# A change to a kernel

A Trainium2 kernel in raw Bass. Each change is traced through the code before it is run; then its result is given, and at the end why.

## The inputs

From the reference program:

~~~python
D_MODEL = 1024
BATCH = 1
SEQ = 1024
DEPTH = 1
N_MIXERS = 3
RMS_EPS = 1e-6
BLOCK = 128
NEG = -1e30
SWA_HEAD_DIM = 64
SWA_HEADS = D_MODEL // SWA_HEAD_DIM
SWA_KV_HEADS = SWA_HEADS // 8
SWA_GROUP = SWA_HEADS // SWA_KV_HEADS
WINDOW = 128
SB_HEAD_DIM = 64
SB_HEADS = D_MODEL // SB_HEAD_DIM
RET_QK_DIM = 256
RET_HEADS = D_MODEL // RET_QK_DIM
RET_V_DIM = 2 * RET_QK_DIM
D_FF = 4 * D_MODEL
N_A = len(range(0, DEPTH, N_MIXERS))
N_B = len(range(1, DEPTH, N_MIXERS))
N_C = len(range(2, DEPTH, N_MIXERS))
GRID_W = 64
CTX_LEN = 256
MLA_HEADS = 8
QK_NOPE = 64
QK_ROPE = 32
QK_DIM = QK_NOPE + QK_ROPE
V_DIM = 64
Q_LORA = 384
KV_LORA = 256
ROPE_THETA = 10000.0
Q_BLOCK = 128
F_GROUPS = 4
F_GROUP_DIM = 128
D_F = F_GROUPS * F_GROUP_DIM
OFF_Q = 0
OFF_KV = OFF_Q + Q_LORA
OFF_KPE = OFF_KV + KV_LORA
OFF_F = OFF_KPE + QK_ROPE
OFF_GA = OFF_F + D_F
OFF_GB = OFF_GA + D_MODEL
N_IN = OFF_GB + D_MODEL
N_EXPERTS = 16
D_EXPERT = 512
CAPACITY_FACTOR = 2
EPS = 1e-6
def setup_inputs(seed=0):
    out = dict(first_inputs(seed))
    for name, value in second_inputs(seed + 1).items():
        if name != "x":
            out[name + "_2"] = value
    return out
def setup_inputs(seed=0):
    import zlib
    import numpy as np
    out = dict(_drawn_inputs(seed))
    spreads = {}
    factors = {'attn_norm': 5.4,
     'mlp_norm': 3.021,
     'final_norm': 2.885,
     'swa_sinks': 2.858,
     'ctx_2': 8.0,
     'c_ctx_2': 8.0,
     'b_mod_2': 4.457,
     'norm1_g_2': 8.0,
     'q_a_norm_g_2': 8.0,
     'kv_a_norm_g_2': 8.0,
     'w_q_up_2': 4.603,
     'q_norm_g_2': 8.0,
     'k_norm_g_2': 8.0,
     'norm2_g_2': 8.0}
    for name, (base, spread) in spreads.items():
        noise = np.random.default_rng([zlib.crc32(name.encode()), seed]).standard_normal(out[name].shape)
        drawn = base * np.exp(spread * noise) if base else spread * noise
        out[name] = __import__('jax').numpy.asarray(drawn.astype(out[name].dtype))
    for name, factor in factors.items():
        out[name] = (out[name] * factor).astype(out[name].dtype)
    return out
~~~

## The kernel

This version passes the check below. Parts that the changes do not touch are left out, as marked.

~~~python
from contextlib import ExitStack
import numpy as np
import concourse.bass as bass
from concourse import mybir
F32 = mybir.dt.float32
F32R = mybir.dt.float32r
U32 = mybir.dt.uint32
ALU = mybir.AluOpType
ACT = mybir.ActivationFunctionType
AX = mybir.AxisListType
P = 128
T = 1024
TC = 256
TA = T + TC
EPS = 1e-6
KB = 1024
MLA_SCALE = 96.0 ** -0.5
O_CONST = 0
O_RING = 7 * KB
N_RAW, N_HL = 3, 4
O_HL = O_RING + N_RAW * 4 * KB
O_X = O_HL + N_HL * 8 * KB
O_U = O_X + 32 * KB
O_V = O_U + 64 * KB
ARENA = O_V + 60 * KB
class Eng:
    def __init__(self, e):
        self.e, self.met = e, {}
    def wait_ge(self, sem, value):
        if self.met.get(id(sem), 0) < value:
            self.met[id(sem)] = value
            self.e.wait_ge(sem, value)
class Steps:
    def __init__(self, sem):
        self.sem, self.value, self.taken = sem, {}, 0
    def plan(self, *steps):
        for s in steps:
            assert s not in self.value, s
            self.value[s] = len(self.value) + 1
# ... lines 40 to 43 left out
    def one(self, *step):
        self.taken += 1
        assert self.value[step] == self.taken, (step, self.value[step], self.taken)
        return self.sem, 1
class Loads:
    def __init__(self, sem):
        self.sem = sem
    def at(self, n):
        return self.sem, 16 * n
class Stage:
    def __init__(self, sem, name, pool=True):
        self.pe, self.act, self.dve = (Steps(sem(f"{name}_{e}")) for e in ("products", "act", "dve"))
        self.pool = Steps(sem(f"{name}_pool")) if pool else None
def build(nc, A, out):
    ctx = ExitStack()
    with ctx:
        _program(nc, A, out, ctx)
# ... lines 61 to 66 left out
def _program(nc, A, out, ctx):
    def sem(name):
        return ctx.enter_context(nc.semaphore(name))
    base = (nc.sbuf_base + 31) // 32 * 32
    ctx.enter_context(nc.sbuf_tensor("arena", [P, ARENA // 4], F32))
    psum = ctx.enter_context(nc.psum_tensor("psum", [P, 8, 512], F32))
    def at(name, shape, off, dt=F32):
        return nc.alloc_sbuf_tensor_at(name, [P] + list(shape), dt, offset=base + off)
    def pair(name, shape, off_hi, off_lo):
        return at(name + "_hi", shape, off_hi, F32R), at(name + "_lo", shape, off_lo, F32R)
    def bank(b, lo=0, hi=512):
        return psum[:, b, lo:hi]
    def two(b, c0=0, c1=1024):
        return psum[:, b:b + 2, :].rearrange("p b n -> p (b n)")[:, c0:c1]
    def half(i):
        return slice(512 * i, 512 * i + 512)
    ident = at("ident", [128], O_CONST)
    ones = at("ones", [128], O_CONST + 512)
    vec = at("vec", [128], O_CONST + 1024)
    mod = at("mod", [64], O_CONST + 1536)
    gq = at("gq", [96], O_CONST + 2048)
    gk = at("gk", [96], O_CONST + 2048 + 384)
    rope = at("rope", [8, 64], O_CONST + 3072)
    small = at("small", [128], O_CONST + 5120)
    st = at("st", [4, 16], O_CONST + 5632)
    modb = at("modb", [64], O_CONST + 5888)
    G1, G2, GF = vec[:, 0:8], vec[:, 8:16], vec[:, 16:24]
    N1, N2 = vec[:, 24:32], vec[:, 32:40]
    GQA, GKVA = vec[:, 40:43], vec[:, 43:45]
# ... lines 96 to 98 left out
    INV1024, INV384, INV256 = vec[:, 113:114], vec[:, 114:115], vec[:, 115:116]
# ... lines 100 to 105 left out
    def next_banks(n=1, but=()):
        b = turn[0]
        while b + n > 8 or set(but) & set(range(b, b + n)):
# ... lines 109 to 119 left out
    class Tile:
        def __init__(self, name, i, width, done):
            self.name, self.i, self.width, self.done = name, i, width, done
# ... lines 123 to 128 left out
    def tile(name, i, done, width=1024):
        tiles.append(Tile(name, i, width, done))
        return len(tiles) - 1
    def place_tiles(ring, first_ring, few, n_few):
        assert n_few % few == 0
        slot_last, place_last, count = {}, {}, {}
        for t, x in enumerate(tiles):
            x.slot = t % N_RAW if t < first_ring else ring[(t - first_ring) % len(ring)]
            x.place = t % few if t < n_few else (t - n_few) % N_HL
            x.raw_before, x.place_before = slot_last.get(x.slot), place_last.get(x.place)
            x.load = count[x.slot] = count.get(x.slot, 0) + 1
            slot_last[x.slot], place_last[x.place] = t, t
    def load_tile(sp, t):
# ... lines 142 to 144 left out
        for mark in (w_raw_free[x.slot] or ()) if x.load == 1 else ():
            sp.wait_ge(*mark)
        sp.e.dma_start(w_raw[x.slot][:, 0:x.width], A[x.name][x.i]).then_inc(w_in[x.slot].sem, 16)
    made = {"hi": 0, "lo": 0}
    resume_at = {}
    def make_hi(act, upto):
        while made["hi"] <= min(upto, len(tiles) - 1):
            x = tiles[made["hi"]]
            act.wait_ge(*w_in[x.slot].at(x.load))
# ... lines 154 to 157 left out
            act.e.activation(w_hl[x.place][0][:, 0:x.width], w_raw[x.slot][:, 0:x.width], ACT.Copy).then_inc(w_hi, 1)
            made["hi"] += 1
    def make_lo(dve, upto):
        while made["lo"] <= min(upto, len(tiles) - 1):
            x = tiles[made["lo"]]
            dve.wait_ge(w_hi, made["lo"] + 1)
            hi, lo = w_hl[x.place]
            dve.e.tensor_tensor(lo[:, 0:x.width], w_raw[x.slot][:, 0:x.width], f(hi[:, 0:x.width]),
                                ALU.subtract).then_inc(w_lo, 1)
            made["lo"] += 1
    def use(pe, t):
        pe.wait_ge(w_lo, t + 1)
        return w_hl[tiles[t].place]
    def cols(w, k, n):
        return w[0][:, k * n:(k + 1) * n], w[1][:, k * n:(k + 1) * n]
# ... lines 173 to 181 stand in the diff
        def plan_banks(self, but=()):
            self.b = next_banks(self.banks, but)
        def buf(self, k):
            return self.sq[1 + k % (len(self.sq) - 1) if k else 0][:, 0:self.w]
        def square(self, act, k, x, *marks):
            for mark in marks:
                act.wait_ge(*mark)
            before = k - (len(self.sq) - 1)
            if before > 0:
                act.wait_ge(*self.s.dve(self.name, "add", before))
            scale = 1.0 if self.scale is None else self.scale[:, k:k + 1]
            act.e.activation(self.buf(k), x, ACT.Square, scale=scale).then_inc(*self.s.act.one(self.name, "sq", k))
        def add(self, dve, k):
            dve.wait_ge(*self.s.act(self.name, "sq", k))
# ... lines 196 to 199 left out
        def sums(self, pe):
            claim(pe, self.b_sum)
            last = (self.s.dve(self.name, "add", self.n - 1) if self.n > 1 else self.s.act(self.name, "sq", 0))
            pe.wait_ge(*last)
            for tb in range(self.nb):
                m = pe.e.matmul(psum[:, self.b_sum, tb:tb + 1], self.sq[0][:, tb * P:(tb + 1) * P], self.inv,
                                start=tb == 0, stop=tb == self.nb - 1, skip_group_check=True)
            m.then_inc(*self.s.pe.one(self.name, "sum"))
            hand_over(self.b_sum, 1, self.s.act(self.name, "sd"))
        def root(self, act, *marks):
# ... lines 210 to 221 stand in the diff
            dve.e.tensor_tensor(dg[:, 0:self.nb, :], ident_rows(self.nb), by_block(r, self.nb),
                                ALU.mult).then_inc(*self.s.dve.one(self.name, "dg"))
        def rows(self, pe, dg):
            claim(pe, self.b, self.banks)
            pe.wait_ge(*self.s.dve(self.name, "dg"))
            for i in range(self.banks):
                w = min(4, self.nb - 4 * i)
                m = pe.e.matmul(psum[:, self.b + i, 0:w * P], ones[:],
                                dg[:, 4 * i:4 * i + w, :].rearrange("p a b -> p (a b)"), start=True, stop=True)
            m.then_inc(*self.s.pe.one(self.name, "row"))
        def row(self):
            return psum[:, self.b:self.b + self.banks, :].rearrange("p b n -> p (b n)")[:, 0:self.w]
        def plan_steps(self):
            self.s.act.plan(*[(self.name, "sq", k) for k in range(self.n)])
            self.s.dve.plan(*[(self.name, "add", k) for k in range(1, self.n)])
            self.plan_end()
        def plan_end(self):
            self.s.act.plan((self.name, "sd"))
            self.s.dve.plan((self.name, "rs"), (self.name, "dg"))
            self.s.pe.plan((self.name, "sum"), (self.name, "row"))
    class Apply:
        def __init__(self, name, nm, gain, src, dst, n=8, shift=None):
            self.name, self.nm, self.gain, self.src, self.dst, self.n, self.shift = name, nm, gain, src, dst, n, shift
            s = nm.s
            for k in range(n + 1):
                if k < n:
                    s.dve.plan((name, "t", k))
                if k and not self.of_pool(k - 1):
                    s.dve.plan((name, "lo", k - 1))
            s.act.plan(*[(name, "hi", k) for k in range(n)])
            if s.pool:
                s.pool.plan(*[(name, "lo", k) for k in range(n) if self.of_pool(k)])
        def of_pool(self, k):
            return self.shift is None and k % 3 == 1 and self.nm.s.pool is not None
        def done(self, k):
            return (self.nm.s.pool if self.of_pool(k) else self.nm.s.dve)(self.name, "lo", k)
        def tmp(self, k):
            return tmp[k % 2][:, 0:self.nm.w]
        def on_dve(self, dve, x_marks, *marks):
            s = self.nm.s
            dve.wait_ge(*s.pe(self.nm.name, "row"))
            for mark in marks:
                dve.wait_ge(*mark)
            for k in range(self.n + 1):
                if k < self.n:
# ... lines 267 to 270 left out
                    dve.e.scalar_tensor_tensor(self.tmp(k), self.src(k), self.gain[:, k:k + 1], self.nm.row(),
# ... lines 272 to 274 left out
        def lo(self, eng, k):
            s, (hi, lo) = self.nm.s, self.dst(k)
# ... lines 277 to 280 left out
        def on_act(self, act, *marks):
            s = self.nm.s
            for mark in marks:
                act.wait_ge(*mark)
            for k in range(self.n):
                act.wait_ge(*s.dve(self.name, "t", k))
                hi = self.dst(k)[0]
# ... lines 288 to 292 left out
        def on_pool(self, pool):
            for k in range(self.n):
                if self.of_pool(k):
                    self.lo(pool, k).then_inc(*self.nm.s.pool.one(self.name, "lo", k))
    X = at("X", [8, 1024], O_X)
    x_in = [Loads(sem(f"x_in{i}")) for i in range(4)]
    sq = [at(f"sq{i}", [1024], O_V + (48 + 4 * i) * KB) for i in range(3)]
    dg = at("dg", [8, P], O_V + 56 * KB)
# ... lines 301 to 304 left out
    R = [at(f"R{i}", [1024], O_X + (16 + 4 * i) * KB) for i in range(2)]
    si = Stage(sem, "in")
    nm1 = Norm("n1", si, 8, sq, INV1024)
    nm1.plan_banks()
    nm1.plan_steps()
    u1 = Apply("u", nm1, G1, lambda k: X[:, k, :], lambda k: ch(U, k))
# ... lines 311 to 316 left out
    def in_sp(sp):
        for i in range(4):
            sp.e.dma_start(X[:, 2 * i:2 * i + 2, :], A["xT"][:, 2 * i:2 * i + 2, :]).then_inc(x_in[i].sem, 16)
    def in_pool(pool):
        for dst, src in ((ident, "ident"), (ones, "ones"), (vec, "vec"), (gq, "gq"), (gk, "gk"), (rope, "rope")):
            pool.e.dma_start(dst[:], A[src]).then_inc(consts.sem, 16)
        u1.on_pool(pool)
    def in_act(act):
# ... lines 325 to 327 left out
        nm1.root(act)
        u1.on_act(act)
    def in_dve(dve):
        for k in range(1, 8):
            nm1.add(dve, k)
        make_lo(dve, T_V)
        nm1.diag(dve, dg)
# ... lines 335 to 338 left out
    def in_pe(pe):
        pe.wait_ge(*consts.at(6))
        nm1.sums(pe)
        nm1.rows(pe, dg)
# ... lines 343 to 346 left out
        for k in range(8):
            pe.wait_ge(*u1.done(k))
            for i in range(2):
                mk = mm3(pe.e, bank(kv_b[i]), cols(wk, k, 128), ch(U, k, 512 * i, 512 * i + 512), k == 0, k == 7)
            if k == 7:
                mk.then_inc(*si.pe.one("k"))
            for i in range(2):
                mv = mm3(pe.e, bank(kv_b[2 + i]), cols(wv, k, 128), ch(U, k, 512 * i, 512 * i + 512), k == 0, k == 7)
# ... lines 355 to 360 left out
    EX = [at(f"EX{z}", [8, 2, 256], O_X + 16 * z * KB) for z in range(2)]
# ... lines 362 to 370 left out
    B_T, B_O = vt_b, (kv_b[2], kv_b[3])
# ... lines 372 to 451 left out
    def v_blocks(i, x):
        src = bank(B_T[i]).rearrange("p (n h d) -> p n h d", n=4, h=2)
# ... lines 454 to 456 left out
    def swa_pool(pool):
        for z in range(2):
            pool.wait_ge(*si.dve("u", "t", 7))
            pool.e.dma_start(bS[z][:], A["bias"][z]).then_inc(bias_in[z].sem, 16)
# ... lines 461 to 464 left out
        for j in range(-1, 6):
# ... lines 466 to 471 left out
            if j + 3 < 8:
                pool.wait_ge(*sw.dve("max", j + 1, 7, 1))
                pool.e.dma_start(bS[(j + 3) % 2][:], A["bias"][j + 3]).then_inc(bias_in[(j + 3) % 2].sem, 16)
# ... lines 475 to 484 left out
    def spill(pool, j, i):
        for x, o in enumerate((Ohi, Olo)):
            pool.e.dma_start(A["os"][x, j, :, half(i)].bitcast(F32R), o[:, half(i)]).then_inc(spill_out[i].sem, 16)
    def reload(pool, j):
        for x in range(2):
            pool.e.dma_start(O1[x][:, j, :], A["os"][x, j].bitcast(F32R)).then_inc(spill_in[j // 5].sem, 16)
    def swa_act(act):
# ... lines 492 to 519 left out
        for i in range(2):
            src, d = v_blocks(i, 0)
            act.wait_ge(*sw.pe("vt", i))
            act.wait_ge(*sw.dve("vz0", 0))
            act.e.activation(d, src, ACT.Copy).then_inc(*sw.act.one("vh", i))
# ... lines 525 to 573 left out
    def swa_dve(dve):
# ... lines 575 to 602 left out
        for i in range(2):
            dve.wait_ge(*sw.act("vh", i))
            dve.wait_ge(*sw.dve("vz0", 1))
            src, d0 = v_blocks(i, 0)
            dve.e.tensor_tensor(v_blocks(i, 1)[1], src, f(d0), ALU.subtract).then_inc(*sw.dve.one("vl", i))
        make_lo(dve, T_Q[1])
        queries(0, 1)
        for j in range(-1, 9):
            for s in range(8):
# ... lines 612 to 655 left out
                if s == 0 and now:
                    dve.wait_ge(*sw.act("sink", j))
                    dve.e.tensor_tensor(sink_e, sink_e, ssum(j), ALU.add).then_inc(*sw.dve.one("sum", j))
                    dve.wait_ge(*sw.dve("sum", j))
                    if j:
                        dve.wait_ge(*sw.act("wide", j - 1))
                    dve.e.reciprocal(rden, sink_e).then_inc(*sw.dve.one("inverse", j))
# ... lines 663 to 787 left out
    def so_pool(pool):
        for i in range(4):
            pool.wait_ge(*sw.pe("turn", 6 + i // 2, 7))
            pool.e.dma_start(X[:, 2 * i:2 * i + 2, :], A["xT"][:, 2 * i:2 * i + 2, :]).then_inc(xr_in[i].sem, 16)
# ... lines 792 to 886 left out
    def row_load(pool, who):
        if who:
            pool.wait_ge(*ml.dve("mod", 95))
        else:
            pool.wait_ge(*so.pe("n2", "sum"))
        pool.e.dma_start(srow[:], A[("c_b", "cc_b")[who]]).then_inc(srow_in.sem, 16)
    def mod_load(pool, n):
        if n < 128:
            if n > 1:
                pool.wait_ge(*ml.dve("mod", n - 2))
            else:
                pool.wait_ge(*so.pe("n2", "sum"))
            pool.e.dma_start(mraw[n % 2][:], A["w_mod"][mod_jobs[n][1]]).then_inc(mraw_in[n % 2].sem, 16)
# ... lines 900 to 904 left out
    def mod_step(dve, n):
        who, i = mod_jobs[n]
# ... lines 907 to 909 left out
        dst = (modb if i % 2 else mod)[:, c:c + 1]
        dve.e.tensor_tensor_reduce(mraw[n % 2][:], mraw[n % 2][:], srow[:, half(i % 2)], 1.0, 0.0, ALU.mult, ALU.add,
                                   dst).then_inc(*ml.dve.one("mod", n))
# ... lines 913 to 1033 left out
    def final_pe(pe):
# ... lines 1035 to 1043 left out
        for y, (b, g) in enumerate(((f_rb, dg), (f_rb1, dgg))):
            claim(pe, b, 2)
            pe.wait_ge(*fn.dve("dg", y))
# ... lines 1047 to 1052 left out
    def final_act(act):
        act.wait_ge(*fn.pe("sums"))
        act.e.activation(s1, psum[:, fs_b, 0:8], ACT.Sqrt, bias=EPSV).then_inc(*fn.act.one("sd", 1))
        act.wait_ge(*fn.dve("ms", 1))
        act.e.activation(s2, ms, ACT.Sqrt, bias=EPSV).then_inc(*fn.act.one("sd", 2))
# ... lines 1058 to 1061 left out
    def final_dve(dve):
# ... lines 1063 to 1073 left out
        dve.wait_ge(*fn.act("sd", 1))
        e.reciprocal(r1, s1).then_inc(*fn.dve.one("r1"))
        dve.wait_ge(*fn.dve("r1"))
        e.tensor_tensor(ms, psum[:, fs_b, 8:16], r1, ALU.mult).then_inc(*fn.dve.one("ms", 0))
        dve.wait_ge(*fn.dve("ms", 0))
        e.tensor_tensor(ms, ms, r1, ALU.mult).then_inc(*fn.dve.one("ms", 1))
        dve.wait_ge(*fn.act("sd", 2))
        e.reciprocal(r2, s2).then_inc(*fn.dve.one("r2"))
# ... lines 1082 to 1084 left out
        for y, (g, r) in enumerate(((dg, r12), (dgg, r1))):
            e.tensor_tensor(g[:], ident_rows(8), by_block(r, 8), ALU.mult).then_inc(*fn.dve.one("dg", y))
# ... lines 1087 to 1133 left out
    def four_pool(pool):
        pool.wait_ge(*fn.pe("sums"))
        pool.e.dma_start(cdr[:], A["dft_c"]).then_inc(cd_in.sem, 16)
        for k in range(8):
            pool.wait_ge(*fo.dve("x1", k))
            pool.e.dma_start(A["x1s"][:, k, :], X[:, k, :]).then_inc(x1_out[k // 2].sem, 16)
# ... lines 1140 to 1186 left out
    def four_pe(pe):
# ... lines 1188 to 1191 left out
        for k in range(8):
            pe.wait_ge(*fn.dve("lo", k))
            for g in range(2):
                for i in range(2):
                    m = mm3(pe.e, bank(f_b[g, i]), cols(ws[g], k, 128), ch(U, k, 512 * i, 512 * i + 512),
# ... lines 1197 to 1202 left out
        for g in range(4):
            if g > 1:
                w = use(pe, T_F[g])
                for i in range(2):
                    b = f_b[g, i]
                    claim(pe, b)
                    for k in range(8):
                        m = mm3(pe.e, bank(b), cols(w, k, 128), ch(U, k, 512 * i, 512 * i + 512), k == 0, k == 7)
# ... lines 1211 to 1247 left out
    for j in range(8):
        if j == 1:
            nc_ = Norm("nc", gb, 8, csq, INV1024, width=TC)
            nc_.plan_banks()
            nc_.plan_steps()
            for k in range(8):
                gb.dve.plan(("ct", k))
                gb.act.plan(("ch", k))
# ... lines 1256 to 1265 left out
    def gates_b_pool(pool):
        pool.wait_ge(*fo.pe("dft", 15))
        pool.e.dma_start(cT[:], A["ctxT"]).then_inc(ctx_in.sem, 16)
        for j in range(8):
            pool.wait_ge(*gb.dve("fo", j, 1))
            pool.e.dma_start(A["ts"][j], tsb[j % 2][:]).then_inc(ts_out[j % 2].sem, 16)
    def gates_b_act(act):
        for j in range(8):
            if j == 1:
                for k in range(8):
                    nc_.square(act, k, cT[:, k, :], ctx_in.at(1))
                nc_.root(act)
                for k in range(8):
                    act.wait_ge(*gb.dve("ct", k))
                    act.e.activation(HC[0][:, k, :], ctmp[k % 2][:], ACT.Identity,
                                     bias=CSH1[:, k:k + 1]).then_inc(*gb.act.one("ch", k))
# ... lines 1282 to 1289 left out
    def gates_b_dve(dve):
        for j in range(8):
            if j == 1:
                for k in range(1, 8):
                    nc_.add(dve, k)
                nc_.diag(dve, cdg)
                dve.wait_ge(*gb.pe("nc", "row"))
                for k in range(8):
# ... lines 1298 to 1301 left out
                    dve.wait_ge(*gb.act("ch", k))
                    dve.e.scalar_tensor_tensor(HC[1][:, k, :], ctmp[k % 2][:], CSH1[:, k:k + 1], f(HC[0][:, k, :]),
                                               ALU.add, ALU.subtract).then_inc(*gb.dve.one("cl", k))
            make_lo(dve, T_FO[j] + 3)
# ... lines 1306 to 1312 left out
    def gates_b_pe(pe):
        for j in range(8):
            if j == 1:
                nc_.sums(pe)
                nc_.rows(pe, cdg)
                hand_over(nc_.b, 1, gb.dve("ct", 7))
            w = use(pe, T_GB[j])
            for i in range(2):
                b = gb_b[j, i]
                claim(pe, b)
                for k in range(8):
                    m = mm3(pe.e, bank(b), cols(w, k, 128), ch(U, k, 512 * i, 512 * i + 512), k == 0, k == 7)
# ... lines 1325 to 1327 left out
            for i in range(2):
                b = fo_b[j, i]
                claim(pe, b)
                for g in range(4):
                    pe.wait_ge(*fo.dve("y", g, i))
                    m = mm3(pe.e, bank(b), cols(w, g, 128), ch(Y, g, 512 * i, 512 * i + 512), g == 0, g == 3)
                m.then_inc(*gb.pe.one("fo", j, i))
                hand_over(b, 1, gb.dve("fo", j, i))
    cqr = at("cqr", [3, 1024], O_X)
    ckr = at("ckr", [2, TA], O_X + 12 * KB)
    kpe = at("kpe", [10, 32], O_X + 30 * KB)
    kpT = at("kpT", [TA], O_V)
    cq = pair("cq", [3, 1024], O_V + 32 * KB, O_V + 44 * KB)
    ck = pair("ck", [2, TA], O_V + 8 * KB, O_V + 18 * KB)
# ... lines 1342 to 1348 stand in the diff
    la_b, kp_b, ga_b = {}, {}, {}
    T_QA, T_KVA, T_GA = [], [], []
    for k in range(3):
        for i in range(2):
            la_b["q", k, i] = next_banks()
            la.pe.plan(("q", k, i))
            la.dve.plan(("q", k, i))
        la.act.plan(("nq", "sq", k))
        if k:
            la.dve.plan(("nq", "add", k))
        T_QA.append(tile("w_qa", k, la.pe("q", k, 1)))
    n_q = Norm("nq", la, 3, sq3, INV384)
    class Norm1(Norm):
        def buf(self, k):
            return self.sq[0][:, 0:self.w]
        def square(self, act, k, x, *marks):
            for mark in marks:
                act.wait_ge(*mark)
            if k:
                act.wait_ge(*self.s.pe(self.name, "part", k - 1))
            act.e.activation(self.buf(k), x, ACT.Square).then_inc(*self.s.act.one(self.name, "sq", k))
        def part(self, pe, k):
            if k == 0:
                claim(pe, self.b_sum)
            pe.wait_ge(*self.s.act(self.name, "sq", k))
            for tb in range(self.nb):
                m = pe.e.matmul(psum[:, self.b_sum, tb:tb + 1], self.sq[0][:, tb * P:(tb + 1) * P], self.inv,
                                start=k == 0 and tb == 0, stop=k == self.n - 1 and tb == self.nb - 1,
                                skip_group_check=True)
            m.then_inc(*self.s.pe.one(self.name, ("part", "sum")[k == self.n - 1], *([] if k == self.n - 1 else [k])))
# ... lines 1379 to 1385 stand in the diff
            la_b["k", k, i] = next_banks(1, held)
            la.pe.plan(("k", k, i))
            la.dve.plan(("k", k, i))
        la.act.plan(("nk", "sq", k), ("ncc", "sq", k))
        la.pe.plan(*([("nk", "part", 0), ("ncc", "part", 0)] if k == 0 else [("nk", "sum"), ("ncc", "sum")]))
        T_KVA.append(tile("w_kva", k, la.pe("k", k, 2)))
    for i in range(3):
        kp_b[i] = next_banks(1, held)
        la.pe.plan(("kp", i))
        la.act.plan(("kp", i))
    T_KPE = tile("w_kpe", 0, la.pe("kp", 2), 256)
# ... lines 1397 to 1426 stand in the diff
        if j == 1:
            return [la.pe("nk", "sum")]
        if j in (2, 3):
            return [ga_out[0].at(1) if j == 2 else a_c.done(0), a_c.done(1)]
        return [a_c.done(0), a_c.done(1)] if j == 4 else [ga_out[ga_slot(j)].at((j - 3) // 2)]
    def ga_act(act, j):
        make_hi(act, min(T_GA[j] + 3, T_VUP))
        for mark in ga_before(j):
            act.wait_ge(*mark)
        for i in range(2):
# ... lines 1437 to 1442 stand in the diff
            b = ga_b[j, i]
            claim(pe, b)
            for k in range(8):
                m = mm3(pe.e, bank(b), cols(w, k, 128), ch(U, k, 512 * i, 512 * i + 512), k == 0, k == 7)
            m.then_inc(*la.pe.one("ga", j, i))
            hand_over(b, 1, la.act("ga", j, i))
    def latent_pe(pe):
        for k in range(3):
            w = use(pe, T_QA[k])
            for i in range(2):
                b = la_b["q", k, i]
                claim(pe, b)
                for kc in range(8):
                    m = mm3(pe.e, bank(b), cols(w, kc, 128), ch(U, kc, 512 * i, 512 * i + 512), kc == 0, kc == 7)
                m.then_inc(*la.pe.one("q", k, i))
                hand_over(b, 1, la.dve("q", k, i))
        for k in range(2):
            w = use(pe, T_KVA[k])
            for i in range(3):
                b = la_b["k", k, i]
                claim(pe, b)
                for kc in range(8):
                    if i < 2:
                        m = mm3(pe.e, bank(b), cols(w, kc, 128), ch(U, kc, 512 * i, 512 * i + 512), kc == 0, kc == 7)
                    else:
                        pe.wait_ge(*gb.dve("cl", kc))
                        m = mm3(pe.e, bank(b, 0, 256), cols(w, kc, 128), ch(HC, kc, 0, 256), kc == 0, kc == 7)
                m.then_inc(*la.pe.one("k", k, i))
                hand_over(b, 1, la.dve("k", k, i))
            n_k.part(pe, k)
            n_c.part(pe, k)
        w = use(pe, T_KPE)
        for i, (src, c0, n) in enumerate(((U, 0, 512), (U, 512, 512), (HC, 0, 256))):
            b = kp_b[i]
            claim(pe, b)
            for kc in range(8):
                m = mm3(pe.e, psum[0:32, b, 0:n], cols(w, kc, 32), ch(src, kc, c0, c0 + n), kc == 0, kc == 7)
            m.then_inc(*la.pe.one("kp", i))
            hand_over(b, 1, la.act("kp", i))
        claim(pe, kt_b)
        for i in range(3):
            pe.wait_ge(*la.act("kp", i))
        for n in range(10):
            m = pe.e.transpose(psum[:, kt_b, 32 * n:32 * n + 32], kpT[0:32, n * P:n * P + P], ident[0:32, 0:32])
# ... lines 1487 to 1499 stand in the diff
            make_hi(act, T_QA[k] + 3)
            n_q.square(act, k, cqr[:, k, :], la.dve("q", k, 1))
        for k in range(2):
            make_hi(act, T_KVA[k] + 3)
            n_k.square(act, k, ckr[:, k, 0:T], la.dve("k", k, 2))
            n_c.square(act, k, ckr[:, k, T:TA], la.dve("nq", "add", 2))
        make_hi(act, T_KPE + 3)
        for i, n in enumerate((512, 512, 256)):
            act.wait_ge(*la.pe("kp", i))
# ... lines 1509 to 1522 stand in the diff
            make_lo(dve, T_QA[k] + 3)
            for i in range(2):
                dve.wait_ge(*la.pe("q", k, i))
                dve.wait_ge(*gb.pe("fo", 7, 1))
                dve.e.tensor_copy(cqr[:, k, half(i)], bank(la_b["q", k, i])).then_inc(*la.dve.one("q", k, i))
            if k:
                n_q.add(dve, k)
        for k in range(2):
            make_lo(dve, T_KVA[k] + 3)
            for i in range(3):
                w = (512, 512, 256)[i]
                dve.wait_ge(*la.pe("k", k, i))
                dve.e.tensor_copy(ckr[:, k, 512 * i:512 * i + w], bank(la_b["k", k, i], 0, w)).then_inc(
                    *la.dve.one("k", k, i))
        make_lo(dve, T_KPE + 3)
# ... lines 1538 to 1555 stand in the diff
    rot = at("rot", [256], O_V + 58 * KB)
    ss = small[:, 0:80]
    rs8 = at("rs8", [80], O_V + 59 * KB)
    VV = at("VV", [10, 8, P], O_U, F32R)
    vq = VV[:].rearrange("p n (c b) (a d) -> p n c (b a) d", c=4, a=2)
    hd = Stage(sem, "heads")
# ... lines 1562 to 1575 left out
    hd.dve.plan(("gq",))
    for who, nb in (("q", 8), ("k", 10)):
        hd.act.plan(*[("sq" + who, n) for n in range(nb)], ("sd" + who,))
        hd.dve.plan(*[("ss" + who, n) for n in range(nb)], ("rs" + who,))
        for n in range(nb):
            hd.dve.plan(("r" + who, n), ("g" + who, n))
            if n < 8:
                hd.pool.plan(*[(x + who, n) for x in ("rot0", "rot1", "cos", "sum")])
    for j in range(3, 8):
        plan_ga(j)
# ... lines 1586 to 1590 left out
    T_VUP = tile("w_vup", 0, hd.pe("v", 9))
    def q_done(n):
        return hd.pool("sumq", n)
    def k_done(n):
        return hd.pool("sumk", n) if n < 8 else hd.dve("gk", n)
    def heads_pe(pe):
        for i3 in range(3):
            w = use(pe, T_QUP[i3])
            for k in range(3):
                pe.wait_ge(*a_q.done(k))
            for n2 in range(4):
                b = q_b[i3, n2]
                claim(pe, b)
                for i in range(2):
                    n = 2 * n2 + i
                    for k in range(3):
                        m = mm3(pe.e, bank(b, 256 * i, 256 * i + 256), ch(cq, k, n * P, n * P + P), cols(w, k, 256),
# ... lines 1608 to 1611 left out
        for x in (a_k, a_c):
            for k in range(2):
                pe.wait_ge(*x.done(k))
        for n in range(10):
            b = k_b[n]
            claim(pe, b)
            for k in range(2):
                m = mm3(pe.e, bank(b), ch(ck, k, n * P, n * P + P), cols(w, k, 512), k == 0, k == 1)
            m.then_inc(*hd.pe.one("k", n))
            hand_over(b, 1, (hd.act if n % 2 else hd.dve)("k", n))
        for j in range(3, 8):
            ga_pe(pe, j)
        w = use(pe, T_VUP)
        for n in range(10):
            b = v_b[n]
            claim(pe, b)
            for k in range(2):
                m = mm3(pe.e, bank(b), ch(ck, k, n * P, n * P + P), cols(w, k, 512), k == 0, k == 1)
            m.then_inc(*hd.pe.one("v", n))
            hand_over(b, 1, hd.dve("v", n))
    def q_copy(i3, n2):
        return (Q[:, 2 * n2:2 * n2 + 2, 256 * i3:256 * i3 + 256],
                bank(q_b[i3, n2]).rearrange("p (a c) -> p a c", a=2))
    def k_copy(n):
        return (K_[:, n, :].rearrange("p (h d) -> p h d", h=8)[:, :, 0:64],
# ... lines 1637 to 1640 left out
    def squares(act, D, who, nb):
        for n in range(nb):
# ... lines 1643 to 1652 left out
            else:
                act.wait_ge(*ga_out[0].at(2))
            act.e.activation(sA[n % 2][:], D[:, n, :], ACT.Square).then_inc(*hd.act.one("sq" + who, n))
        act.wait_ge(*hd.dve("ss" + who, nb - 1))
        if who == "k":
            act.wait_ge(*hd.dve("rq", 7))
        act.e.activation(rs8[:, 0:8 * nb], ss[:, 0:8 * nb], ACT.Sqrt, bias=EPSV, scale=1.0 / 96).then_inc(
            *hd.act.one("sd" + who))
    def heads_act(act):
# ... lines 1662 to 1665 left out
                act.wait_ge(*hd.pe("q", i3, n2))
                act.e.activation(d, s, ACT.Copy).then_inc(*hd.act.one("q", i3, n2))
        make_hi(act, T_KUP + 3)
        for n in range(1, 10, 2):
            d, s = k_copy(n)
            act.wait_ge(*hd.pe("k", n))
# ... lines 1672 to 1685 stand in the diff
                dve.wait_ge(*hd.act("sdq"))
            dve.e.tensor_reduce(ss[:, 8 * n:8 * n + 8], sA[n % 2][:].rearrange("p (h d) -> p h d", h=8), AX.X,
                                ALU.add).then_inc(*hd.dve.one("ss" + who, n))
        dve.wait_ge(*hd.act("sd" + who))
        dve.e.reciprocal(rs8[:, 0:8 * nb], rs8[:, 0:8 * nb]).then_inc(*hd.dve.one("rs" + who))
        dve.wait_ge(*hd.dve("rs" + who))
        dve.wait_ge(*hd.dve("gq"))
        for n in range(nb):
            Dn = D[:, n, :].rearrange("p (h d) -> p h d", h=8)
            dve.e.tensor_tensor(Dn, Dn, rs8[:, 8 * n:8 * n + 8].unsqueeze(2).to_broadcast([P, 8, 96]),
                                ALU.mult).then_inc(*hd.dve.one("r" + who, n))
# ... lines 1697 to 1702 stand in the diff
            for n2 in (0, 2):
                d, s = q_copy(i3, n2)
                dve.wait_ge(*hd.pe("q", i3, n2))
                dve.e.tensor_copy(d, s).then_inc(*hd.dve.one("q", i3, n2))
        make_lo(dve, T_KUP + 3)
        for n in range(0, 10, 2):
            d, s = k_copy(n)
            dve.wait_ge(*hd.pe("k", n))
# ... lines 1711 to 1720 stand in the diff
            dve.e.tensor_tensor(d, s, f(v_copy(n, 0)[0]), ALU.subtract).then_inc(*hd.dve.one("v", n))
    def rotate(pool, D, who, n):
        Dn = D[:, n, :].rearrange("p (h d) -> p h d", h=8)
        Dr = Dn[:, :, 64:96].rearrange("p h (a s i) -> p h a s i", a=2, s=2)
        Rt = rot[:].rearrange("p (h a s i) -> p h a s i", h=8, a=2, s=2)
        tb = rope[:, n, :]
        sn = tb[:, 32:64].rearrange("p (a s i) -> p a s i", a=2, s=2)
        pool.wait_ge(*hd.dve("g" + who, n))
        if (who, n) != ("q", 0):
            pool.wait_ge(*hd.pool("sum" + (who if n else "q"), n - 1 if n else 7))
# ... lines 1731 to 1738 left out
        pool.e.tensor_tensor(Dn[:, :, 64:96], Dn[:, :, 64:96], rot[:].rearrange("p (h d) -> p h d", h=8),
                             ALU.add).then_inc(*hd.pool.one("sum" + who, n))
    def heads_pool(pool):
        for n in range(10):
            pool.wait_ge(*la.dve("kpe"))
            pool.wait_ge(*hd.pe("q", 2, 3))
            pool.wait_ge(*ga_out[1].at(1))
            pool.wait_ge(*la.pe("ncc", "row"))
            pool.e.tensor_copy(K_[:, n, :].rearrange("p (h d) -> p h d", h=8)[:, :, 64:96],
                               kpe[:, n, :].unsqueeze(1).to_broadcast([P, 8, 32])).then_inc(*hd.pool.one("kpe", n))
        for n in range(8):
# ... lines 1750 to 1757 stand in the diff
    qT = [pair(f"qT{i}", [1024], hl_place(1 + i), hl_place(1 + i) + 4 * KB) for i in range(2)]
    kT2 = [pair(f"kT2_{i}", [TA], O_V + 10 * i * KB, O_V + (10 * i + 5) * KB) for i in range(2)]
    PB = [at(f"PB{i}", [TA], o) for i, o in enumerate([O_U + (40 + 5 * i) * KB for i in range(4)]
                                                      + [O_V + 20 * KB])]
    MP = [pair(f"MP{i}", [512], o, o + 2 * KB) for i, o in enumerate((O_U + 60 * KB, hl_place(3),
                                                                      hl_place(3) + 4 * KB, O_X + 24 * KB))]
    o_low = [at(f"o_low{i}", [256], O_V + (25 + i) * KB) for i in range(2)]
    wide = [at(f"wide{i}", [4, P], O_X + (28 + 2 * i) * KB) for i in range(2)]
    nmx = small[:, 0:8]
    rinv = small[:, 8:24]
    S = psum[:, 0:5, :].rearrange("p b n -> p (b n)")
# ... lines 1769 to 1773 left out
    def s_of(m, c0=0, c1=TA):
        return S[:, TA * (m % 2) + c0:TA * (m % 2) + c1]
# ... lines 1776 to 1871 left out
    def o_col(c):
        return Q[:, :, 192 * c:192 * c + 128]
    def heads_of(who):
        return (Q, 8, qT) if who == "turn_q" else (K_, 10, kT2)
    def o_split(c):
        return [at_s.dve("split", c)] * 2 if c < 3 else [at_s.dve("split", 3, i) for i in range(2)]
    def attn_pe(pe):
        def turn_heads(who, h, i):
            D, nb, _ = heads_of(who)
            t_free(pe, who, h, i)
            for n in range(4 * i, min(4 * i + 4, nb)):
                pe.wait_ge(*(q_done(n) if who == "turn_q" else k_done(n)))
                m = pe.e.transpose(psum[0:96, t_bank(who, h, i), (n - 4 * i) * P:(n - 4 * i + 1) * P],
                                   D[:, n, 96 * h:96 * h + 96], ident[:])
# ... lines 1886 to 1942 left out
    def attn_act(act):
        def turn_heads(who, h, i):
            D, nb, dst = heads_of(who)
# ... lines 1946 to 1949 left out
            else:
                act.wait_ge(*hd.pe("v", 9))
                for s in range(2, 4):
                    act.wait_ge(*ga_out[s].at(s))
# ... lines 1954 to 2008 left out
    def attn_dve(dve):
        def turn_heads(who, h, i):
            D, nb, dst = heads_of(who)
# ... lines 2012 to 2014 left out
            dve.e.tensor_tensor(lo, psum[0:96, t_bank(who, h, i), 0:w], f(hi), ALU.subtract).then_inc(
# ... lines 2016 to 2038 left out
        for n in STEPS:
# ... lines 2040 to 2063 left out
            if is_invert(n):
# ... lines 2065 to 2068 left out
                dve.e.reciprocal(rinv, msum(c)).then_inc(*at_s.dve.one("inverse", c))
# ... lines 2070 to 2110 left out
    def merge_pool(pool):
        pool.wait_ge(*at_s.dve("split", 3, 1))
        for i in range(4):
            pool.wait_ge(*x1_out[i].at(2))
            pool.e.dma_start(X[:, 2 * i:2 * i + 2, :], A["x1s"][:, 2 * i:2 * i + 2, :]).then_inc(x1_in[i].sem, 16)
        for s in range(2):
            pool.wait_ge(*ts_out[s].at(4))
        for s, n in enumerate((2, 1, 2, 3)):
            pool.wait_ge(*ga_out[s].at(n))
        for j in range(8):
            if j > 1:
                pool.wait_ge(*mg.dve("ga", j - 2, 1))
            pool.e.dma_start(gal[j % 2][:], A["gas"][j]).then_inc(ga_in[j % 2].sem, 16)
            if j > 1:
                pool.wait_ge(*mg.dve("sum", j - 2))
            pool.e.dma_start(tsl[j % 2][:], A["ts"][j]).then_inc(ts_in[j % 2].sem, 16)
    def o_of(c, x):
        return oT[x][:, c, :].rearrange("p (b q) -> p b q", b=8)
    def merge_act(act):
        for j in range(8):
            make_hi(act, T_AO[j] + 3)
            act.wait_ge(*mg.dve("sum", j))
# ... lines 2133 to 2137 left out
    def merge_dve(dve):
        for j in range(8):
# ... lines 2140 to 2148 left out
            dve.wait_ge(*mg.dve("ga", j, 1))
            dve.wait_ge(*ts_in[z].at(j // 2 + 1))
            dve.e.tensor_tensor(mtm[z][:], mtm[z][:], tsl[z][:], ALU.add).then_inc(*mg.dve.one("sum", j))
# ... lines 2152 to 2199 left out
    row = [at(f"row{i}", [1024], O_V + (40 + 4 * i) * KB) for i in range(5)]
# ... lines 2201 to 2226 left out
    def router_pool(pool):
        pool.e.dma_start(wr[:], A["w_r"]).then_inc(wr_in.sem, 16)
        for r in range(16):
            pool.wait_ge(*rt.act("row", r))
            dst = A["h2s"] if r < 8 else out
            n = r % 8
            pool.e.dma_start(dst[n * P:n * P + P, :], row[r % 5][:]).then_inc(row_out[r % 5].sem, 16)
# ... lines 2234 to 2252 left out
    def router_dve(dve):
# ... lines 2254 to 2266 left out
        e.tensor_reduce(su8, aff[:], AX.X, ALU.add).then_inc(*rt.dve.one("sum"))
        dve.wait_ge(*rt.dve("sum"))
        e.reciprocal(su8, su8).then_inc(*rt.dve.one("inv"))
        dve.wait_ge(*rt.dve("inv"))
# ... lines 2271 to 2289 left out
        e.tensor_copy(gcol[:], psum[:, top_b, 0:16]).then_inc(*rt.dve.one("gcol"))
        e.tensor_copy(icol[:], psum[:, top_b, 16:32]).then_inc(*rt.dve.one("icol"))
        e.tensor_tensor(dg2[:], ident_rows(8), by_block(GT2, 8), ALU.mult).then_inc(*rt.dve.one("dg2"))
    def router_pe(pe):
# ... lines 2294 to 2313 left out
        for r in range(16):
            src, n = (H2, X)[r // 8], r % 8
# ... lines 2316 to 2325 left out
        pe.e.transpose(psum[:, top_b, 16:32], idxf[0:16, :], ident[0:16, 0:16]).then_inc(*rt.pe.one("top"))
# ... lines 2327 to 2544 left out
def constants():
# ... lines 2546 to 2552 left out
    inv = (1.0 / (np.float32(10000.0) ** (np.arange(8, dtype=np.float32) / np.float32(8)))).astype(np.float32)
# ... lines 2554 to 2622 left out
def kernel(**inputs):
# ... lines 2624 to 2626 left out
    arrays, A = {}, {}
    for name, a in lay_out(**{k: np.asarray(v) for k, v in inputs.items()}).items():
        arrays[f"in_{name}"] = a
        A[name] = nc.dram_tensor(f"in_{name}", a.shape, F32, kind="ExternalInput").ap()
    for name, shape in SCRATCH.items():
        A[name] = nc.dram_tensor(name, shape, F32, kind="Internal").ap()
# ... lines 2633 to 2636 left out
~~~

## The check

Each version is built for the chip and then run in the instruction-level simulator with its race detector on. The run must end, and the outputs must be finite and agree with the reference within bounds. A version can fail by a data race, a semaphore race, a deadlock, NaN or inf, wrong values, a read of memory that it has not written, or a refusal by the build. The simulator fills memory that was never written with NaN and refuses most reads of bytes that still belong to an earlier tile.

## Change 1, to the kernel above

~~~diff
--- before.py
+++ after.py
@@ -173,9 +173,10 @@
     def ch(t, k, c0=0, c1=1024):
         return t[0][:, k, c0:c1], t[1][:, k, c0:c1]
     class Norm:
-        def __init__(self, name, sg, n, sq, inv, width=T, slot=0, but=(), scale=None):
+        def __init__(self, name, sg, n, sq, inv, width=T, slot=0, but=(), scale=None, col=0):
             self.name, self.s, self.n, self.sq, self.inv, self.w, self.slot = name, sg, n, sq, inv, width, slot
             self.nb, self.scale = width // P, scale
+            self.col = slice(col, col + self.nb)
             self.banks = (self.nb + 3) // 4
             self.b_sum = next_banks(1, but)
             self.b = None
@@ -210,12 +211,12 @@
             act.wait_ge(*self.s.pe(self.name, "sum"))
             for mark in marks:
                 act.wait_ge(*mark)
-            act.e.activation(st[:, self.slot, 0:self.nb], psum[:, self.b_sum, 0:self.nb], ACT.Sqrt,
+            act.e.activation(st[:, self.slot, self.col], psum[:, self.b_sum, 0:self.nb], ACT.Sqrt,
                              bias=EPSV).then_inc(*self.s.act.one(self.name, "sd"))
         def diag(self, dve, dg, *marks):
-            r = st[:, self.slot + 1, 0:self.nb]
+            r = st[:, self.slot + 1, self.col]
             dve.wait_ge(*self.s.act(self.name, "sd"))
-            dve.e.reciprocal(r, st[:, self.slot, 0:self.nb]).then_inc(*self.s.dve.one(self.name, "rs"))
+            dve.e.reciprocal(r, st[:, self.slot, self.col]).then_inc(*self.s.dve.one(self.name, "rs"))
             dve.wait_ge(*self.s.dve(self.name, "rs"))
             for mark in marks:
                 dve.wait_ge(*mark)
@@ -1342,7 +1343,9 @@
     sq3 = [at(f"sq3_{i}", [1024], O_X + (22 + 4 * i) * KB) for i in range(2)]
     sqk = at("sqk", [1024], O_V + 56 * KB)
     dg3 = at("dg3", [8, P], O_V + 28 * KB)
-    gas = [at("gas0", [1024], O_X + 24 * KB), at("gas1", [1024], O_V + 56 * KB),
+    dgk = at("dgk", [8, P], O_X + 26 * KB)
+    dgc = at("dgc", [2, P], O_CONST + 6 * KB)
+    gas = [at("gas0", [1024], O_X + 22 * KB), at("gas1", [1024], O_V + 56 * KB),
            at("gas2", [1024], O_V), at("gas3", [1024], O_V + 4 * KB)]
     ga_out = [Loads(sem(f"ga_out{i}")) for i in range(4)]
     la = Stage(sem, "latent")
@@ -1379,7 +1382,7 @@
             if k == self.n - 1:
                 hand_over(self.b_sum, 1, self.s.act(self.name, "sd"))
     n_k = Norm1("nk", la, 2, [sqk], INV256, slot=2)
-    n_c = Norm1("ncc", la, 2, [sq3[1]], INV256, width=TC)
+    n_c = Norm1("ncc", la, 2, [sq3[1]], INV256, width=TC, col=8)
     held = (n_k.b_sum, n_c.b_sum)
     for k in range(2):
         for i in range(3):
@@ -1397,30 +1400,26 @@
     kt_b = next_banks(1, held)
     la.pe.plan(("kpt",))
     la.dve.plan(("kpe",))
-    def plan_norm_end(nm, name, n, gain, src, dst, but=()):
-        nm.plan_banks(but)
-        la.act.plan((nm.name, "sd"))
-        la.dve.plan((nm.name, "rs"), (nm.name, "dg"))
-        la.pe.plan((nm.name, "row"))
-        return Apply(name, nm, gain, src, dst, n=n)
-    la.pe.plan(("nq", "sum"))
-    a_q = plan_norm_end(n_q, "cq", 3, GQA, lambda k: cqr[:, k, :], lambda k: ch(cq, k), held)
-    a_k = plan_norm_end(n_k, "ck", 2, GKVA, lambda k: ckr[:, k, 0:T], lambda k: ch(ck, k, 0, T), held[1:])
-    a_c = plan_norm_end(n_c, "cc", 2, GKVA, lambda k: ckr[:, k, T:TA], lambda k: ch(ck, k, T, TA))
     def plan_ga(j):
         for i in range(2):
             ga_b[j, i] = next_banks()
             la.pe.plan(("ga", j, i))
             la.act.plan(("ga", j, i))
         T_GA.append(tile("w_ga", j, la.pe("ga", j, 1)))
-    for j in range(3):
+    la.pe.plan(("nq", "sum"))
+    for nm, but in ((n_q, held), (n_k, held), (n_c, held)):
+        nm.plan_banks(but)
+        la.act.plan((nm.name, "sd"))
+        la.dve.plan((nm.name, "rs"), (nm.name, "dg"))
+    plan_ga(0)
+    la.pe.plan(*[(x, "row") for x in ("nq", "nk", "ncc")])
+    a_q = Apply("cq", n_q, GQA, lambda k: cqr[:, k, :], lambda k: ch(cq, k), n=3)
+    a_k = Apply("ck", n_k, GKVA, lambda k: ckr[:, k, 0:T], lambda k: ch(ck, k, 0, T), n=2)
+    a_c = Apply("cc", n_c, GKVA, lambda k: ckr[:, k, T:TA], lambda k: ch(ck, k, T, TA), n=2)
+    for j in range(1, 3):
         plan_ga(j)
     def ga_slot(j):
         return j % 2 if j < 3 else 2 + j % 2
-    def ga_store(pool, j):
-        s = ga_slot(j)
-        pool.wait_ge(*la.act("ga", j, 1))
-        pool.e.dma_start(A["gas"][j], gas[s][:]).then_inc(ga_out[s].sem, 16)
     def ga_before(j):
         if j == 0:
             return [la.pe("nq", "sum"), la.pe("ncc", "sum")]
@@ -1437,6 +1436,9 @@
             act.wait_ge(*la.pe("ga", j, i))
             act.e.activation(gas[ga_slot(j)][:, half(i)], bank(ga_b[j, i]), ACT.Sigmoid).then_inc(
                 *la.act.one("ga", j, i))
+        s = ga_slot(j)
+        act.wait_ge(*la.act("ga", j, 1))
+        act.e.dma_start(A["gas"][j], gas[s][:]).then_inc(ga_out[s].sem, 16)
     def ga_pe(pe, j):
         w = use(pe, T_GA[j])
         for i in range(2):
@@ -1487,13 +1489,14 @@
         m.then_inc(*la.pe.one("kpt"))
         hand_over(kt_b, 1, la.dve("kpe"))
         n_q.sums(pe)
+        ga_pe(pe, 0)
         n_q.rows(pe, dg3)
         hand_over(n_q.b, 2, la.dve("cq", "t", 2))
-        n_k.rows(pe, dg3)
+        n_k.rows(pe, dgk)
         hand_over(n_k.b, 2, la.dve("ck", "t", 1))
-        n_c.rows(pe, dg3)
+        n_c.rows(pe, dgc)
         hand_over(n_c.b, 1, la.dve("cc", "t", 1))
-        for j in range(3):
+        for j in range(1, 3):
             ga_pe(pe, j)
     def latent_act(act):
         for k in range(3):
@@ -1509,14 +1512,15 @@
             act.e.activation(kpT[0:32, 512 * i:512 * i + n], psum[0:32, kp_b[i], 0:n], ACT.Copy).then_inc(
                 *la.act.one("kp", i))
         n_q.root(act)
+        n_k.root(act)
+        n_c.root(act)
+        ga_act(act, 0)
         for s in range(2):
             act.wait_ge(*ts_out[s].at(4))
         a_q.on_act(act)
-        n_k.root(act)
         a_k.on_act(act, la.pe("kpt"))
-        n_c.root(act, la.dve("nq", "dg"))
         a_c.on_act(act)
-        for j in range(3):
+        for j in range(1, 3):
             ga_act(act, j)
     def latent_dve(dve):
         for k in range(3):
@@ -1538,18 +1542,17 @@
         dve.wait_ge(*la.pe("kpt"))
         dve.e.tensor_copy(kpe[:].rearrange("p a b -> p (a b)"), bank(kt_b, 0, 320)).then_inc(*la.dve.one("kpe"))
         n_q.diag(dve, dg3)
+        n_k.diag(dve, dgk, la.pe("nq", "sum"))
+        n_c.diag(dve, dgc)
+        make_lo(dve, T_GA[0] + 3)
         a_q.on_dve(dve, lambda k: [])
-        n_k.diag(dve, dg3, la.pe("nq", "row"))
         a_k.on_dve(dve, lambda k: [], a_q.done(1), a_q.done(2))
-        n_c.diag(dve, dg3, la.pe("nk", "row"))
         a_c.on_dve(dve, lambda k: [], a_k.done(0), a_k.done(1))
-        for j in range(3):
+        for j in range(1, 3):
             make_lo(dve, min(T_GA[j] + 3, T_VUP))
     def latent_pool(pool):
         for ap in (a_q, a_k, a_c):
             ap.on_pool(pool)
-        for j in range(3):
-            ga_store(pool, j)
     Q = at("Q", [8, 768], O_X)
     K_ = at("K", [10, 768], O_V + 28 * KB)
     sA = [at(f"sA{i}", [768], O_X + (24 + 3 * i) * KB) for i in range(2)]
@@ -1672,14 +1675,15 @@
             act.wait_ge(*ga_out[1].at(1))
             act.e.activation(d, s, ACT.Copy).then_inc(*hd.act.one("k", n))
         squares(act, Q, "q", 8)
+        ga_act(act, 3)
         squares(act, K_, "k", 10)
-        for j in range(3, 8):
+        for j in range(4, 8):
             ga_act(act, j)
         for n in range(10):
             d, s = v_copy(n, 0)
             act.wait_ge(*hd.pe("v", n))
             act.e.activation(d, s, ACT.Copy).then_inc(*hd.act.one("v", n))
-    def norm_heads(dve, D, who, nb, gain):
+    def norm_heads(dve, D, who, nb, gain, lo_after):
         for n in range(nb):
             dve.wait_ge(*hd.act("sq" + who, n))
             if who == "k":
@@ -1697,6 +1701,8 @@
             dve.wait_ge(*hd.dve("r" + who, n))
             dve.e.tensor_tensor(Dn, Dn, gain[:].unsqueeze(1).to_broadcast([P, 8, 96]), ALU.mult).then_inc(
                 *hd.dve.one("g" + who, n))
+            if n in lo_after:
+                make_lo(dve, lo_after[n])
     def heads_dve(dve):
         for i3 in range(3):
             make_lo(dve, T_QUP[i3] + 3)
@@ -1711,10 +1717,8 @@
             dve.wait_ge(*ga_out[1].at(1))
             dve.e.tensor_copy(d, s).then_inc(*hd.dve.one("k", n))
         dve.e.tensor_scalar(gq[:], gq[:], MLA_SCALE, None, ALU.mult).then_inc(*hd.dve.one("gq"))
-        norm_heads(dve, Q, "q", 8, gq)
-        norm_heads(dve, K_, "k", 10, gk)
-        for j in range(3, 8):
-            make_lo(dve, min(T_GA[j] + 3, T_VUP))
+        norm_heads(dve, Q, "q", 8, gq, {6: T_GA[6]})
+        norm_heads(dve, K_, "k", 10, gk, {2: T_GA[7], 6: T_VUP})
         for n in range(10):
             d, s = v_copy(n, 1)
             dve.wait_ge(*hd.act("v", n))
@@ -1750,8 +1754,6 @@
             rotate(pool, Q, "q", n)
         for n in range(8):
             rotate(pool, K_, "k", n)
-        for j in range(3, 8):
-            ga_store(pool, j)
     F_AO = (len(tiles) - T_Q[7] - 1) % N_HL
     def hl_place(i):
         return O_HL + 8 * KB * ((F_AO + i) % N_HL)
~~~

### Trace

**Step 1, hunks in order.**
- Norm: adds `col`. `root` and `diag` use columns `col:col+nb` of `st`.
- Buffers: adds `dgk` (O_X+26K) and `dgc` (O_CONST+6K). `gas0` moves from O_X+24K to O_X+22K.
- `n_c`: gets `col=8`.
- Plans: the three `sd`/`rs`/`dg` come first, then `ga 0`, then the rows, applies, and ga 1 and 2. `ga_store` is removed.
- `ga_act`: now issues the gas DMA on the ACT queue.
- `latent_pe`/`act`/`dve`/`pool`: reordered to match; ga 0 comes early.
- Heads: `ga_act(3)` sits between the squares, and `make_lo` moves into `norm_heads`. The pool stores are gone.

**Step 2, `st` and `dgc`.** `st` is [4,16], 256 bytes, 5632..5888. `n_q` uses row 0 and row 1, columns 0:8. `n_c` uses columns 8:10. `n_k` uses rows 2 and 3. All are disjoint, so dropping `la.dve("nq","dg")` from `n_c.root` loses nothing. `dgc` is 2·128·4 = 1024 bytes at 6144..7168; `modb` ends at 6144 and O_RING is 7168. Lines 96 to 98 are left out, and no printed `at` line places another name in that KB.

**Step 3, is `dgk` written while its bytes are in use?** It covers O_X 26..30K, the same as `sq3[1]`, which `n_c.part` reads as stationary data. `n_k.diag(dve, dgk, la.pe("nq", "sum"))` waits for a PE step after `("ncc","sum")` in the same counter, and the Trainium skill's TensorE page has matmuls complete in program order. `kpe` starts at 30K. The new wait orders the write.

**Step 4, step order against plans.**
- PE plan: nq sum, ga 0 (two), rows nq, nk, ncc, ga 1, ga 2. Code: `n_q.sums`, `ga_pe(0)`, three rows, ga 1..2. Equal.
- ACT plan: sd×3, ga 0, then the hi steps of cq, ck, cc, then ga 1, 2. Code is equal.
- DVE plan: rs/dg three times, then the applies. Equal.

No assertion in `one` fires.

**Step 5, can the early ga 0 block?** `ga_pe(0)` needs `w_lo` for T_GA[0], and `make_lo(dve, T_KPE + 3)` has made it. ACT reaches `ga_act(0)` after roots that need only PE sums, all issued before. If a ga 0 bank coincides with a sum or row bank, the `claim` waits on an `sd`, which ACT reaches before ga 0. The later `n_q.rows` claim could wait on act ga 0, which needs only PE ga 0. DVE's `make_lo(T_GA[0]+3)` needs hi from `make_hi` in `ga_act(0)`, whose place belonged to the kpe tile, already used. No cycle appears.

**Step 6, heads order.** `make_lo(dve, T_KUP + 3)` covers up to GA5 if the tiles follow in order (the tile lines are left out). Q norm at n=6 asks for GA6. Its hi comes in `ga_act(3)` through `T_GA[3] + 3`, after the Q squares, which by then are done. K norm at n=2 asks for GA7 and at n=6 for VUP. ACT makes both in `ga_act(4)` and `ga_act(5)`, after `squares(K_)`, and those wait on DVE `ss` and `rq` steps issued earlier. PE needs only tiles up to GA5 for these. It progresses.

**Step 7, store on ACT.** `act.wait_ge(*la.act("ga", j, 1))` precedes the DMA, so the data have landed. Slot 0 is used by j=0 and j=2; j=2 waits `ga_out[0].at(1)`. Slot 1 is used once, slots 2 and 3 by 4, 6 and 3, 5, 7 with counts `(j-3)//2`. One increment of each semaphore is in flight at a time.

**Step 8, `gas0` at its new place, first use.** It covers O_X 22..26K. `ckr` is 12..22K, ending exactly there. `sq3[0]` is 22..26K, last read by nq sum, which `ga_before(0)` waits for. `dgk` starts at 26K. The first use is safe.

**Step 9, `gas0` at its last use.** What writes 22..26K next? `Q = at("Q", [8, 768], O_X)` has 8 rows of 3072 bytes, ending at 24576 = 24K. Before the change `gas0` began at 24K, touching only `sA`. Now 22..24K belongs to both. Row 7 is 21504..24576:
- `q_copy(0, 3)`: columns 0..255, bytes 21504..22528, no overlap.
- `q_copy(1, 3)`: 22528..23552, the first KB of `gas0`.
- `q_copy(2, 3)`: 23552..24576, the second KB.

DVE's copies take n2 = 0 and 2, rows up to 5, and stay clear. n2 = 3 is on ACT.

**Step 10, is the DMA of j=2 ordered before those copies?** ACT issues `act.e.dma_start(A["gas"][2], gas[0])` at the end of `ga_act(act, 2)`. It increments `ga_out[0]` to 32 when it has landed. Issue on ACT's queue is not completion; the DMA reads SBUF on the SDMA engines. The next printed lines are `act.wait_ge(*hd.pe("q", i3, n2))` and the activation. That PE step depends on `a_q.done`, weight tiles and bank claims, which carry marks of engines, none of them `ga_out[0]`. The first printed wait for `ga_out[0].at(2)` is in `squares`, after all Q copies, guarding `sA`. `heads_pool` waits only `ga_out[1]`, and later still.

**Step 11, could left-out lines hold the wait?** Lines 1662 to 1665 are four lines before the wait, which stands two loops deep. The i3 loop, the n2 loop, the assignment of `d, s` and a `make_hi` for T_QUP, the twin of DVE's `make_lo`, fill all four. They are also not altered by the diff, and at the old offset no such wait was needed. `w_raw_free` marks are unseen, but they gate SP loads of weights. The printed lines leave the read of `gas0` and the write of Q's row 7 unordered.

**Step 12, other removals.** The pool stores took `la.act` waits with them, and those are now on ACT. `merge_pool` waits `ga_out` counts (2, 1, 2, 3), which match the DMAs 0/2, 1, 4/6, 3/5/7. K copies wait `ga_out[1].at(1)` for `gas1`. Nothing lost there.

**Step 13, weighing.** PE needs a whole i3 round before `q_copy(1, 3)`, so the values may well come out right. The missing happens-before remains on every schedule, and a race detector that works from semaphores should report it. The forecast is a data race between the ga 2 store's read and ACT's Q copy at O_X+22K.

Verdict before the run: it fails with a data race (chance of passing: 12 in 100).

### Result

The version failed with a data race.

~~~text
RaceCondition: Single-core race (core 0)
WRITE(Q_166) without proper synchronization with prior op READ(gas0_162) that updates ga_out0 to 32, but this WRITE only waited on ga_out0 >= 16. The prior op is SDMA packets on HWDGE queue of Activation (qActDynamicHW) engines 0,1,2,3,4,5,6,7,8,9,10,11,12,13,14,15 (#2 on engine 0).
Prior Instruction I-3099 : ACT DMACopy wait:S[latent_act]>=26 out=[dt.float32@gas_set+262144:[[1024, 128], [1, 1024]]] in=[dt.float32@gas0_162_set:[[1024, 128], [1, 1024]]] queue=qActDynamicHW mode=Copy oob_is_err=True cce_op=AluOpType.bypass single_packet=False ant_dge_precooked=True  update:S[ga_out0]+=16
Current Instruction I-3111 : ACT Activation wait:S[heads_products]>=8 out=[dt.float32@Q_166_set+4864:[[6144, 128], [768, 2], [1, 256]]] in=[dt.float32@psum_set+2560:[[4096, 128], [1, 512]], 0, 1, 0] func=ActivationFunctionType.Copy  update:S[heads_act]++1
~~~

## Trying a fix

Steps 9 and 10 found it. The READ is ga 2's store from `gas0`, raising `ga_out0` to 32; the WRITE at `Q` offset 4864 = 6·768 + 256 is `q_copy(1, 3)`, which waited only for 16. A wait before ACT's Q copies keeps the new `gas0` clear of `dgk`.

~~~diff
--- before.py
+++ after.py
@@ -1668,4 +1668,5 @@
                 d, s = q_copy(i3, n2)
                 act.wait_ge(*hd.pe("q", i3, n2))
+                act.wait_ge(*ga_out[0].at(2))
                 act.e.activation(d, s, ACT.Copy).then_inc(*hd.act.one("q", i3, n2))
         make_hi(act, T_KUP + 3)
~~~

Both stores from `gas0` are complete at a count of 32, so neither `q_copy(1, 3)` nor `q_copy(2, 3)` can overtake the second store's read. ACT issued that store earlier, and nothing in it depends on a Q copy, so the wait cannot deadlock. DVE reaches row 7 only after ACT's squares. The remaining risk is a later fault hidden by this one, in the unseen users of the O_CONST+6K space or in the reordered heads. Chance of passing: 85 in 100.

The patched version passed the check.

The run confirms that the wait for 32 closes the race and that no later fault shows; it was not run on a chip. It cures the fault but adds more order than needed: of ACT's Q copies only `q_copy(1, 3)` and `q_copy(2, 3)` write bytes of `gas0`, yet the first Q copy on ACT already waits. Guarding the wait with `i3 and n2 == 3` would narrow it; that form was not run.

## Why change 1 failed

The deciding rule, from the Trainium skill's DMA page, is that only the full completion increment shows that a DMA is done; an earlier place on ACT's queue does not order the DMA's read before a later activation's write. Before the change `gas0` began at 24 KB, exactly where Q ends, so the wait in `squares`, after the Q copies, had only `sA` to guard. A chip could store Q values into `gas` if the store ran late.

The trace in hindsight. Step 9 decided it, by setting Q's end at 24576 bytes against `gas0` at 22 KB and picking `q_copy(1, 3)`. Step 10 found the missing wait. Step 11 guessed at the left-out lines before the Q copy; the message's "only waited on ga_out0 >= 16" confirms that no wait for 32 stands there. Step 5 is wrong that a `ga 0` claim on a row bank would wait on an `sd`: only the sum banks are handed over to an `sd`, and `latent_pe` claims the row banks after `ga 0`, so such a claim waits for the bank's earlier use; the step's conclusion stands. Step 2 left open whether an unseen name uses the bytes of `dgc`, and step 6 assumed the tile order after T_KUP. The patched version keeps `dgc` and the heads order and passes, so the check finds no fault in either.

To carry over. When a buffer read by an outgoing DMA moves, compute its end and start in bytes against every later tenant. For each new overlap, find what orders every write there after the DMA's read. For a write by a compute engine, a wait on the DMA's full completion count gives that order, made by that engine or by another whose later step it waits for.
